# A change to a kernel

A Trainium2 kernel in raw Bass. Each change is traced through the code before it is run; then its result is given, and at the end why.

## The inputs

From the reference program:

~~~python
D_MODEL = 2048
BATCH = 1
SEQ = 256
DEPTH = 2
EPS = 1e-6
MLA_HEADS = 8
MLA_Q_RANK = 512
MLA_KV_RANK = 256
MLA_NOPE = 128
MLA_ROPE = 64
MLA_V = 128
MLA_OUT = MLA_HEADS * MLA_V
ROPE_BASE = 10000.0
Q_BLOCK = 128
SSD_HEADS = 8
SSD_HEAD_DIM = 64
SSD_GROUPS = 2
SSD_STATE = 128
SSD_CONV = 4
SSD_CHUNK = 128
SSD_INNER = SSD_HEADS * SSD_HEAD_DIM
SSD_CONV_DIM = SSD_INNER + 2 * SSD_GROUPS * SSD_STATE
GLA_HEADS = 4
GLA_HEAD_K = 64
GLA_HEAD_V = 128
GLA_GATE_RANK = 16
GLA_GATE_TAU = 16.0
GLA_CHUNK = 64
GLA_KD = GLA_HEADS * GLA_HEAD_K
GLA_VD = GLA_HEADS * GLA_HEAD_V
D_FF = 5632
FFN_CONV = 3
D_MIX = MLA_OUT + SSD_INNER + GLA_VD
IN_SIZES = (MLA_Q_RANK, MLA_KV_RANK, MLA_ROPE,
            SSD_INNER, SSD_CONV_DIM, SSD_HEADS,
            GLA_KD, GLA_KD, GLA_VD, GLA_GATE_RANK, GLA_VD)
D_IN = MLA_Q_RANK + MLA_KV_RANK + MLA_ROPE + SSD_INNER + SSD_CONV_DIM + SSD_HEADS + 2 * GLA_KD + 2 * GLA_VD + GLA_GATE_RANK
~~~

The reference program's inputs, by name, type and shape:

~~~text
x: float32 [1, 256, 2048]
attn_norm: float32 [2, 2048]
w_in: float32 [2, 2048, 3928]
mla_q_norm: float32 [2, 512]
mla_w_uq: float32 [2, 512, 1536]
mla_kv_norm: float32 [2, 256]
mla_w_ukv: float32 [2, 256, 2048]
ssd_conv_w: float32 [2, 4, 1024]
ssd_conv_b: float32 [2, 1024]
ssd_dt_bias: float32 [2, 8]
ssd_a_log: float32 [2, 8]
ssd_d: float32 [2, 8]
ssd_norm: float32 [2, 512]
gla_w_gk: float32 [2, 16, 256]
gla_b_gk: float32 [2, 256]
gla_norm: float32 [2, 128]
w_out: float32 [2, 2048, 2048]
ffn_norm: float32 [2, 2048]
ffn_w_gate: float32 [2, 2048, 5632]
ffn_w_up: float32 [2, 2048, 5632]
ffn_dw_w: float32 [2, 3, 5632]
ffn_dw_b: float32 [2, 5632]
ffn_w_down: float32 [2, 5632, 2048]
final_norm: float32 [2048]
~~~

## The kernel

This version passes the check below. Parts that the changes do not touch are left out, as marked.

~~~python
import numpy as np
import concourse.bass as bass
from concourse import mybir
from contextlib import ExitStack
F32 = mybir.dt.float32
F32R = mybir.dt.float32r
U8 = mybir.dt.uint8
ALU = mybir.AluOpType
ACT = mybir.ActivationFunctionType
AX = mybir.AxisListType
P = 128
D = 2048
T = 256
DEPTH = 2
EPS = 1e-6
KT = D // P
# ... lines 17 to 19 left out
SSD_H, SSD_P, SSD_TAPS, XBC = 8, 64, 4, 8
GLA_CH = 64
GLA_TAU = 16.0
LEVELS = 6
FT = 44
HALF = FT // 2
FTAPS = 3
# ... lines 27 to 29 left out
IN_TILES = 31
MIX_GLOW, MIX_DT = 64, 96
CHUNK = 16 * P
DOWN_KT = 11
DOWN_CHUNK = DOWN_KT * P
RAW, SPLIT = 2, 2
PIECES = 2
OFFSET = CHUNK // PIECES
WIDE = (CHUNK // 2, CHUNK // 2)
DOWN_KTS = (6, 5)
NARROW = (DOWN_KTS[0] * P, DOWN_KTS[1] * P)
N_MLA, N_OUT, N_OUT_MLA, CHUNKS = 31, 36, 44, 204
QUADS = CHUNKS // 4
Q_GATE = (13, 32)
Q_DOWN = (24, 43)
# ... lines 45 to 56 left out
        for piece in range(PIECES):
# ... lines 58 to 61 left out
    for half in range(2):
# ... lines 63 to 68 left out
TURN, TURNS = _turns()
HEAD_AT = {3 * h // 2: h for h in range(HEADS_MLA)}
C_UNUSED, C_FFN, C_QG, C_KVG, C_SSDG, C_DSK, C_GLAG, C_BGK = 0, 16, 32, 36, 38, 42, 46, 47
C_DTB, C_ALOG, C_CONV, C_CONVB, C_FW, C_FB, C_WGK = 49, 57, 65, 97, 105, 237, 281
NPAR = C_WGK + 256
K_ID, K_ONES, K_SWAP, K_TRI, K_COS, K_SIN, K_MASK = 0, 128, 256, 384, 512, 768, 1024
NCONST = K_MASK + 384
def build(nc, x_in, gains_in, params_in, consts_in, masks_in, front_in, out_in, gate_in, down_in, y_out):
    ctx = ExitStack()
    with ctx:
        def sb(name, shape, dt=F32, where=ctx):
            return where.enter_context(nc.sbuf_tensor(name, shape, dt))
        x = sb("x", [P, KT, T])
        raw = sb("raw", [P, RAW, CHUNK])
        w_hi = sb("w_hi", [P, SPLIT, CHUNK], F32R)
        w_lo = sb("w_lo", [P, SPLIT, CHUNK], F32R)
        par = sb("par", [P, NPAR])
        const = sb("const", [P, NCONST])
        gains = sb("gains", [P, (DEPTH + 1) * KT])
        masks = sb("masks", [P, LEVELS * P + 2 * T], U8)
        ssq = sb("ssq", [P, T])
        sqt = sb("sqt", [P, T])
        rstd = sb("rstd", [P, T])
# ... lines 92 to 103 left out
        with ExitStack() as first:
            h_hi = sb("h_hi", [P, KT, T], F32R, first)
            h_lo = sb("h_lo", [P, KT, T], F32R, first)
# ... lines 107 to 113 left out
        with ExitStack() as first:
            proj = sb("proj", [P, IN_TILES, T], F32, first)
            with ExitStack() as mixers:
                xc = sb("xc", [P, XBC, T], F32, mixers)
                e3 = sb("e3", [P, 3, 2 * T], F32, mixers)
                q3 = sb("q3", [P, 3, 2 * T], F32, mixers)
                kq = sb("kq", [P, 2, 2 * T], F32, mixers)
                attn = sb("attn", [P, 2, 4 * P], F32, mixers)
# ... lines 122 to 129 stand in the diff
            gs = sb("gs", [P, 2, T], F32, second)
            cv = sb("cv", [P, 2, T], F32, second)
            sl = sb("sl", [P, 2, T], F32, second)
            us = sb("us", [P, 2, T], F32, second)
            hv = sb("hv", [P, 2, T], F32, second)
# ... lines 135 to 142 left out
        bank = [ctx.enter_context(nc.psum_tensor(f"bank{i}", [P, 512], F32)) for i in range(8)]
        def scol(i, n=1):
            return small[:, i:i + n]
        def flat(ap):
            return ap.rearrange("p a t -> p (a t)")
# ... lines 148 to 159 left out
        ropet = proj[:, T_CQ + 1:T_CQ + 5, :]
# ... lines 161 to 164 left out
        sum_rstd = dsx[:, 0:T]
        o_sq = e3[:].rearrange("p a t -> p (a t)")[:, 0:1024].rearrange("p (a t) -> p a t", a=2)
        o_rstd = q3[:].rearrange("p a t -> p (a t)")[:, 0:1024].rearrange("p (a t) -> p a t", a=2)
# ... lines 168 to 174 stand in the diff
        s_params_free = sem("params_free")
        s_y_stored = sem("y_stored")
        s_eps_set = sem("eps_set")
        s_hi_ready = sem("hi_ready")
        s_lo_ready = sem("lo_ready")
        s_pieces_used = sem("pieces_used")
        s_x_ready = sem("x_ready")
        s_h_hi_ready = sem("h_hi_ready")
        s_h_ready = sem("h_ready")
        s_sq_ready = sem("sq_ready")
        s_ssq_added = sem("ssq_added")
        s_sums_ready = sem("sums_ready")
        s_rstd_log = sem("rstd_log")
        s_rstd_ready = sem("rstd_ready")
# ... lines 189 to 191 left out
        s_gate_step = sem("gate_step")
        s_gate_ready = sem("gate_ready")
        s_gate_silu = sem("gate_silu")
        s_hid_ready = sem("hid_ready")
        s_hid_hi_ready = sem("hid_hi_ready")
        s_hid_split = sem("hid_split")
# ... lines 198 to 249 left out
        s_vec_step = sem("vec_step")
# ... lines 251 to 276 left out
        s_gl_scan = sem("gl_scan")
        s_final_ready = sem("final_ready")
        s_passed_act = sem("passed_act")
# ... lines 280 to 289 stand in the diff
        s_gl_kqd = sem("gl_kqd")
# ... lines 291 to 297 stand in the diff
            if on_act != by_act:
                return
            copy = nc.scalar.copy if on_act else nc.vector.tensor_copy
            engine.wait_ge(s_pieces_used, (c0 + N_MLA + c) * PIECES + (piece + 1 + SPLIT * PIECES))
            for n, b in enumerate(mla_banks(c, piece)):
                source, two = bank[b][:, :], bank[b][:, :].rearrange("p (a t) -> p a t", a=2)
                if c == 0:
                    copy(qp[:, 2 * piece:2 * piece + 2, :], two).then_inc(bank_free[b], 1)
                elif c < 3:
                    at = 4 * (c - 1) + 2 * piece
                    copy(qn[:, at:at + 2, :], two).then_inc(bank_free[b], 1)
                elif c == 3:
                    at = 4 * piece + 2 * n
                    copy(kn[:, at:at + 2, :], two).then_inc(bank_free[b], 1)
                else:
                    copy(vv[:, n, piece * 512:piece * 512 + 512], source).then_inc(bank_free[b], 1)
        block = ctx.enter_context(nc.Block())
# ... lines 315 to 326 stand in the diff
                    for j in range(4):
                        load(front_in, L * 36 + i * 4 + j, c0 + i * 4 + j, j)
                with sp.Fori(0, 4) as i:
                    for j in range(4):
                        load(out_in, L * 16 + i * 4 + j, c0 + N_OUT + i * 4 + j, j)
                for half in range(2):
                    with sp.Fori(0, 11) as i:
                        for j in range(4):
# ... lines 335 to 361 stand in the diff
                nc.scalar.activation(h_hi[:, bass.ds(tile, 1), :], x[:, bass.ds(tile, 1), :], ACT.Copy,
                                     scale=gain).then_inc(s_h_hi_ready, 1)
                act.wait_ge(s_ssq_added, nth + 1)
                act.sem_inc(s_passed_act, 1)
                nc.scalar.activation(sqt[:], x[:, bass.ds(tile, 1), :].rearrange("p a t -> p (a t)"),
                                     ACT.Square).then_inc(s_sq_ready, 1)
            def token_rstd(nth):
                act.wait_ge(s_sums_ready, nth + 1)
# ... lines 370 to 381 stand in the diff
                c0, q0 = L * CHUNKS, L * QUADS
# ... lines 383 to 389 stand in the diff
                def head_weights(h):
                    act.wait_ge(s_masked, 8 * L + h + 1)
                    for qb, first, end in ((0, 0, P), (1, P, 3 * P)):
                        nc.scalar.activation(prob[:, h % 4, first:end], prob[:, h % 4, first:end], ACT.Exp, scale=SCALE,
                                             bias=scol(192 + 2 * h + qb), accum_out=scol(224 + 2 * h + qb)).then_inc(s_prob_ready, 1)
                def head_transposed(h):
# ... lines 396 to 398 left out
                    nc.scalar.copy(probt[:, h % 2, :], bank[6][:, 0:3 * P]).then_inc(s_probt_copied, 1)
                def head_out(h):
                    act.wait_ge(s_o_ready, 8 * L + h + 1)
# ... lines 402 to 407 stand in the diff
                    if s >= N_MLA:
                        mla_evac(act, True, L, c0, s - N_MLA, 1)
                    if s == 2:
                        act.wait_ge(s_params_loaded, 16 * (L + 1))
                        nc.scalar.activation(scol(64, 8), par[:, C_ALOG:C_ALOG + 8], ACT.Exp).then_inc(s_neg_a, 1)
# ... lines 413 to 465 left out
                    if s == 27:
                        for k in range(6):
                            act.wait_ge(s_mla_normed, 2 * L + (1 if k < 4 else 2))
                            nc.scalar.activation(cata_hi[:, k, :], proj[:, T_CQ + k, :], ACT.Copy,
                                                 scale=par[:, C_QG + k:C_QG + k + 1]).then_inc(s_mla_hi, 1)
# ... lines 471 to 485 left out
                    if s == 31:
# ... lines 487 to 489 left out
                        for k in range(4):
                            nc.scalar.activation(catb_hi[:, k, :], y_ssd[:, k, :], ACT.Copy,
                                                 scale=par[:, C_SSDG + k:C_SSDG + k + 1]).then_inc(s_y_hi, 1)
                    if s == 32:
                        act.wait_ge(s_gl_osum, L + 1)
                        for q in range(2):
                            nc.scalar.activation(o_rstd[:, q, :], bank[6 + q][:, :], ACT.Ln, bias=eps[:],
                                                 scale=1.0 / P).then_inc(s_gl_olog, 1)
                        act.wait_ge(s_gl_olog, 2 * (L + 1))
                        nc.scalar.activation(o_rstd, o_rstd, ACT.Exp, scale=-0.5).then_inc(s_gl_orstd, 1)
# ... lines 500 to 503 left out
                for k in range(2 * KT):
# ... lines 505 to 507 left out
                        head_transposed(HEAD_AT[k - 2])
                    if k - 3 in HEAD_AT:
                        head_out(HEAD_AT[k - 3])
# ... lines 511 to 535 stand in the diff
                            for piece in range(PIECES):
                                hi(quad * 4 + jj + 2, quad + (jj + 2) // 4, (jj + 2) % 4, piece, widths)
                        if half == 1 and jj % 2 == 1:
                            m = i * 4 + jj // 2
                            refresh(m, L * 2 * KT + KT + m, gains[:, bass.ds((L + 1) * KT + m, 1)])
                    act.sem_inc(s_passed_act, 1)
                    with act.Fori(0, 3) as i:
                        for jj in range(8):
                            down_chunk(i, jj, NARROW)
                    for jj in range(8):
                        down_chunk(3, jj, NARROW if jj < 6 else (WIDE if half == 0 else None))
            token_rstd(2 * DEPTH)
        @block.vector
# ... lines 549 to 557 stand in the diff
                dve.wait_ge(s_h_hi_ready, nth + 1)
                nc.vector.scalar_tensor_tensor(out=h_lo[:, at, :], in0=x[:, at, :], scalar=gain,
                                               in1=h_hi[:, at, :].bitcast(F32), op0=ALU.mult,
                                               op1=ALU.subtract).then_inc(s_h_ready, 1)
                dve.wait_ge(s_sq_ready, nth + 1)
                dve.wait_ge(s_ssq_added, nth + 1)
                nc.vector.tensor_tensor(ssq[:], ssq[:], sqt[:], ALU.add).then_inc(s_ssq_added, 1)
            nc.vector.memset(eps[:], EPS).then_inc(s_eps_set, 1)
            dve.sem_inc(s_lo_ready, RAW * PIECES)
            dve.sem_inc(s_params_free, 1)
# ... lines 568 to 590 stand in the diff
                def step(self, ins):
                    ins.then_inc(self.counted, 1)
# ... lines 593 to 595 left out
            with dve.Fori(0, DEPTH) as L:
                c0 = L * CHUNKS
# ... lines 598 to 604 left out
                def after_piece(chunk, piece):
                    dve.wait_ge(s_pieces_used, (c0 + chunk) * PIECES + (piece + 1 + SPLIT * PIECES))
# ... lines 607 to 612 left out
                def convolve(t):
                    for k in range(SSD_TAPS):
                        at = C_CONV + SSD_TAPS * t + SSD_TAPS - 1 - k
                        tap = par[:, at:at + 1]
# ... lines 617 to 686 left out
                def head_scores(h):
# ... lines 688 to 690 left out
                    row = prob[:, h % 4, :]
# ... lines 692 to 696 left out
                    nc.vector.tensor_scalar(scol(192 + 2 * h, 2), scol(208 + 2 * h, 2), -SCALE, None, ALU.mult).then_inc(s_masked, 1)
                def head_normalise(h):
                    dve.wait_ge(s_prob_ready, 16 * L + 2 * h + 2)
                    row = prob[:, h % 4, :]
                    step(nc.vector.reciprocal(scol(240 + 2 * (h % 4), 2), scol(224 + 2 * h, 2)))
                    settle()
                    step(nc.vector.tensor_scalar(row[:, 0:P], row[:, 0:P], scol(240 + 2 * (h % 4)), None, ALU.mult))
                    settle()
                    nc.vector.tensor_scalar(row[:, P:3 * P], row[:, P:3 * P], scol(241 + 2 * (h % 4)), None, ALU.mult).then_inc(s_prob_norm, 1)
                def head_out(h):
# ... lines 707 to 716 stand in the diff
                        mla_evac(dve, False, L, c0, s - N_MLA, 0)
                    ahead(s, 1)
                    if s >= N_MLA:
                        mla_evac(dve, False, L, c0, s - N_MLA, 1)
                    if 1 <= s <= 8:
                        convolve(s - 1)
                    if s == 2:
# ... lines 724 to 727 left out
                        nc.vector.scalar_tensor_tensor(out=scol(16, 16), in0=scol(0, 16), scalar=-1.0, in1=scol(0, 16),
                                                       op0=ALU.mult, op1=ALU.min).then_inc(s_dt_abs, 1)
                    if s == 3:
# ... lines 731 to 739 left out
                        nc.vector.tensor_tensor(dec[:].rearrange("p c h t -> p (c h) t"),
                                                scol(96, 16).unsqueeze(2).to_broadcast([P, 16, P]),
                                                tri.unsqueeze(1).to_broadcast([P, 16, P]), ALU.mult).then_inc(s_ta_ready, 1)
# ... lines 743 to 751 left out
                    if s == 9:
                        dve.wait_ge(s_gl_pre, L + 1)
                        for k in range(2):
                            step(nc.vector.tensor_scalar(g_raw[:, k * T:(k + 1) * T], bank[2][:, k * T:(k + 1) * T],
                                                         par[:, C_BGK + k:C_BGK + k + 1], None, ALU.add))
                        settle()
# ... lines 758 to 763 stand in the diff
                        settle()
                        nc.vector.tensor_tensor_scan(g_cum, keep, g_raw, 0.0, ALU.mult, ALU.add).then_inc(s_gl_scan, 1)
                        dve.wait_ge(s_gl_scan, L + 1)
                    if s == 11:
                        dve.wait_ge(s_xs_t, 3 * (L + 1))
                        for c in range(TP):
                            nc.vector.tensor_tensor(heads(xdt[:, c, :]), heads(bank[5 + c][:, :]),
                                                    scol(80 + 8 * c, 8).unsqueeze(2).to_broadcast([P, 8, SSD_P]),
                                                    ALU.mult).then_inc(s_xdt_ready, 1)
# ... lines 773 to 776 left out
                    if s == 12:
                        dve.wait_ge(s_ds_exp, L + 1)
                        dve.wait_ge(s_xdt_ready, 2 * (L + 1))
                        nc.vector.tensor_tensor(heads(dsx[:]), heads(xdt[:, 0, :]),
                                                scol(128, 8).unsqueeze(2).to_broadcast([P, 8, SSD_P]), ALU.mult).then_inc(s_dsx_ready, 1)
                        dve.wait_ge(s_seg_exp, 2 * (L + 1))
                        for c in range(TP):
                            for g in range(2):
                                nc.vector.tensor_tensor(dec[:, c, 4 * g:4 * g + 4, :], dec[:, c, 4 * g:4 * g + 4, :],
                                                        gm[:, 2 * c + g:2 * c + g + 1, :].to_broadcast([P, 4, P]),
                                                        ALU.mult).then_inc(s_m_ready, 1)
                    if s == 13:
                        dve.wait_ge(s_ea_exp, 2 * (L + 1))
                        for g in range(2):
                            nc.vector.tensor_tensor(cea[:, 4 * g:4 * g + 4, :], cea[:, 4 * g:4 * g + 4, :],
                                                    xc[:, 6 + g:7 + g, P:T].to_broadcast([P, 4, P]), ALU.mult).then_inc(s_cea_ready, 1)
                        level_distances(0)
                    if s == 14:
                        g_v = g_cum.rearrange("p (n b) -> p n b", b=GLA_CH)
                        step(nc.vector.tensor_tensor(kq[:, 0, :].rearrange("p (n b) -> p n b", b=GLA_CH),
                                                     g_v[:, :, GLA_CH - 1:GLA_CH].to_broadcast([P, 8, GLA_CH]), g_v, ALU.subtract))
                        step(nc.vector.tensor_copy(kq[:, 1, :], g_cum))
                        settle()
                        dve.sem_inc(s_gl_kqd, 1)
                        nc.vector.memset(attn[:], 0.0).then_inc(s_gl_zero, 1)
                    if s == 16:
# ... lines 803 to 809 left out
                        dve.sem_inc(s_y_skip, 1)
# ... lines 811 to 905 left out
                for k in range(2 * KT):
# ... lines 907 to 916 left out
                    nc.vector.tensor_tensor(x[:, m, :], x[:, m, :], bank[b][:, 0:T], ALU.add).then_inc(bank_free[b], 1)
                    if k >= KT - 4:
                        dve.wait_ge(bank_free[b], L * TURNS[b] + (TURN["out", k] + 2))
                    if k == KT:
                        dve.wait_ge(s_ssq_zeroed, 2 * L + 1)
                    if k >= KT:
                        dve.sem_inc(s_x_ready, 1)
                    ahead(N_OUT + k // 2, k % 2)
# ... lines 925 to 966 stand in the diff
                        dve.wait_ge(s_ssq_zeroed, 2 * L + 2)
                    def down_chunk(i, jj, widths):
                        chunk = c0 + Q_DOWN[half] * 4 + i * 8 + jj
                        if widths:
                            lo(chunk + 2, jj + 2, 0, widths)
                        if jj % 2 == 1:
                            b, m = jj // 2, i * 4 + jj // 2
                            dve.wait_ge(s_pieces_used, chunk * PIECES + (PIECES + SPLIT * PIECES))
                            xt = x[:, bass.ds(m, 1), :].rearrange("p a t -> p (a t)")
                            nc.vector.tensor_tensor(xt, xt, bank[b][:, 0:T], ALU.add).then_inc(bank_free[b], 1)
                        if widths:
                            lo(chunk + 2, jj + 2, 1, widths)
                        if jj % 2 == 1 and half == 1:
                            dve.wait_ge(bank_free[b], L * TURNS[b] + i + (TURN["down", half, b] + 2))
                            dve.sem_inc(s_x_ready, 1)
                            refresh(m, L * 2 * KT + KT + m, gains[:, bass.ds((L + 1) * KT + m, 1)])
                    dve.sem_inc(s_passed_dve, 1)
# ... lines 984 to 988 left out
                    if half == 0:
                        for b in range(4):
                            dve.wait_ge(bank_free[b], L * TURNS[b] + (TURN["down", 0, b] + 5))
            dve.wait_ge(s_rstd_ready, 2 * DEPTH + 1)
            dve.sem_inc(s_passed_dve, 1)
            with dve.Fori(0, KT) as m:
                xt = x[:, bass.ds(m, 1), :].rearrange("p a t -> p (a t)")
                nc.vector.scalar_tensor_tensor(out=xt, in0=xt, scalar=gains[:, bass.ds(DEPTH * KT + m, 1)],
                                               in1=rstd[:], op0=ALU.mult, op1=ALU.mult).then_inc(s_final_ready, 1)
# ... lines 998 to 1004 stand in the diff
                nc.tensor.matmul(out, w_high, rhs_lo, start=False, stop=False)
                return nc.tensor.matmul(out, w_low, rhs_hi, start=False, stop=last)
            def piece_ready(chunk, piece):
                pe.wait_ge(s_lo_ready, chunk * PIECES + (piece + 1 + RAW * PIECES))
            def unit(j, piece, u, n=P):
                at = slice(OFFSET * piece + u * n, OFFSET * piece + (u + 1) * n)
                return w_hi[:, j % SPLIT, at], w_lo[:, j % SPLIT, at]
# ... lines 1012 to 1030 stand in the diff
                    for piece in range(PIECES):
                        piece_ready(c0 + N_MLA + c, piece)
                        for n, b in enumerate(mla_banks(c, piece)):
                            pe.wait_ge(bank_free[b], L * TURNS[b] + (TURN["mla", c, piece, b] + 1))
                            if c < 3:
                                for a in range(2):
                                    for k in range(4):
                                        last = three(bank[b][:, a * T:(a + 1) * T], unit(j, piece, 4 * a + k),
# ... lines 1039 to 1044 left out
                            else:
                                at = slice(n * P, n * P + P)
# ... lines 1047 to 1052 left out
                def gla_level(e):
                    for q in range(2):
# ... lines 1055 to 1058 left out
                        for n in range(4):
                            at = slice(n * P, (n + 1) * P)
# ... lines 1061 to 1085 left out
                def head_values(h):
                    pe.wait_ge(s_probt_copied, 8 * L + h + 1)
                    if h >= 1:
                        pe.wait_ge(s_o_lo, 8 * L + h)
                    pt, v = probt[:, h % 2, :], vv[:, :, h * P:(h + 1) * P]
                    nc.tensor.matmul(bank[7][:, 0:P], v[:, 0, :], pt[:, 0:P], start=True, stop=True)
# ... lines 1092 to 1097 stand in the diff
                        pe.sem_inc(s_passed_pe, 1)
                        for c in range(TP):
                            last = nc.tensor.transpose(bank[4][:, 8 * c:8 * c + 8], mix[MIX_DT:MIX_DT + 8, c * P:(c + 1) * P],
# ... lines 1101 to 1192 left out
                    if s == 30:
# ... lines 1194 to 1200 left out
                        for q in range(2):
                            rows = slice(64 * q, 64 * q + 64)
                            for hp in range(2):
                                head = 2 * hp + q
                                for c in range(TP):
# ... lines 1206 to 1208 left out
                                    for n in (2 * c, 2 * c + 1):
                                        if n == 0:
                                            continue
                                        at = slice(hp * T + n * 64, hp * T + (n + 1) * 64)
# ... lines 1213 to 1222 left out
                    if s == 33:
                        for b in range(2):
                            pe.wait_ge(bank_free[b], L * TURNS[b] + (TURN["mla", 0, b, b] + 2))
                        pe.wait_ge(s_gl_olog, 2 * (L + 1))
                        for b in range(2):
                            for k in range(2):
# ... lines 1229 to 1235 stand in the diff
                        mla_chunk(s - N_MLA)
                for b in range(4):
                    pe.wait_ge(bank_free[b], L * TURNS[b] + (TURN["out", b] + 1))
# ... lines 1239 to 1241 left out
                for k in range(2 * KT):
# ... lines 1243 to 1251 left out
                    if k == KT:
                        pe.wait_ge(s_o_lo, 8 * (L + 1))
                    chunk, piece = N_OUT + k // 2, k % 2
                    rhs_hi, rhs_lo = (catb_hi, catb_lo) if k < KT else (cata_hi, cata_lo)
                    piece_ready(c0 + chunk, piece)
                    pe.wait_ge(bank_free[k % 4], L * TURNS[k % 4] + (TURN["out", k] + 1))
# ... lines 1258 to 1271 stand in the diff
                        for jj in range(8):
                            b, part, j = jj // 2, jj % 2, jj % 4
                            for piece in range(PIECES):
                                piece_ready(c0 + Q_DOWN[half] * 4 + i * 8 + jj, piece)
                                if part == 0 and piece == 0:
                                    pe.wait_ge(bank_free[b], L * TURNS[b] + i + (TURN["down", half, b] + 1))
# ... lines 1278 to 1281 left out
                                last.then_inc(s_pieces_used, 1)
# ... lines 1283 to 1289 left out
def kernel(**inputs):
# ... lines 1291 to 1295 left out
    at = lambda start, n: order.extend(range(start, start + n))
    at(1344, 1024); at(2888, 512); at(2376, 256); at(2632, 256); at(0, 512); at(512, 256); at(832, 512); at(3416, 512)
    front, outw, gate, down, params = [], [], [], [], []
# ... lines 1299 to 1347 left out
    masks = np.zeros((P, LEVELS * P + 2 * T), f)
# ... lines 1349 to 1353 left out
    gains = np.concatenate([_cols(a["attn_norm"][l]) for l in range(DEPTH)] + [_cols(a["final_norm"])], 1)
# ... lines 1355 to 1373 left out
~~~

## The check

Each version is built for the chip and then run in the instruction-level simulator with its race detector on. The run must end, and the outputs must be finite and agree with the reference within bounds. A version can fail by a data race, a semaphore race, a deadlock, NaN or inf, wrong values, a read of memory that it has not written, or a refusal by the build. The simulator fills memory that was never written with NaN and refuses most reads of bytes that still belong to an earlier tile.

## Change 1, to the kernel above

~~~diff
--- before.py
+++ after.py
@@ -122,8 +122,8 @@
                 gm = sb("gm", [P, 4, P], F32, mixers)
                 dsx = sb("dsx", [P, SSD_H * SSD_P], F32, mixers)
             with ExitStack() as start:
-                x_g = sb("x_g", [P, KT, T], F32, start)
                 x_sq = sb("x_sq", [P, KT, T], F32, start)
+                masks_raw = sb("masks_raw", [P, LEVELS * P + 2 * T], F32, start)
         with ExitStack() as second:
             hid_hi = sb("hid_hi", [P, HALF, T], F32R, second)
             hid_lo = sb("hid_lo", [P, HALF, T], F32R, second)
@@ -168,7 +168,7 @@
         o_y = attn
         def sem(name):
             return ctx.enter_context(nc.semaphore(name))
-        s_x_loaded = [sem("x_loaded0"), sem("x_loaded1")]
+        s_x_loaded = [sem(f"x_loaded{i}") for i in range(4)]
         s_consts_loaded = sem("consts_loaded")
         s_masks_set = sem("masks_set")
         s_params_loaded = sem("params_loaded")
@@ -280,10 +280,9 @@
         s_passed_dve = sem("passed_dve")
         s_passed_pe = sem("passed_pe")
         s_gains_loaded = sem("gains_loaded")
-        s_start_sq = sem("start_sq")
-        s_start_xg = sem("start_xg")
+        s_start_sum = sem("start_sum")
+        s_masks_loaded = sem("masks_loaded")
         s_start_hi = sem("start_hi")
-        s_start_lo = sem("start_lo")
         s_in_taken = sem("in_taken")
         s_y_skip = sem("y_skip")
         s_gl_kq = sem("gl_kq")
@@ -291,7 +290,7 @@
         s_gl_kd = sem("gl_kd")
         s_gl_qe = sem("gl_qe")
         s_ssq_zeroed = sem("ssq_zeroed")
-        raw_landed = [sem(f"raw_landed{i}") for i in range(RAW)]
+        raw_landed = [sem(f"raw_landed{i}") for i in range(RAW * PIECES)]
         bank_free = [sem(f"bank_free{i}") for i in range(4)]
         def mla_evac(engine, on_act, L, c0, c, piece):
             by_act = {0: False, 1: True, 2: True, 3: piece == 0, 4: piece == 1}[c]
@@ -315,12 +314,16 @@
         @block.sync
         def _(sp):
             sp.dma_start(gains[:], gains_in).then_inc(s_gains_loaded, 16)
-            for k in range(2):
-                sp.dma_start(x[:, 8 * k:8 * k + 8, :], x_in[:, 8 * k:8 * k + 8, :]).then_inc(s_x_loaded[k], 16)
-            def load(source, row, chunk, j, width=CHUNK):
-                sp.wait_ge(s_lo_ready, chunk * PIECES + PIECES)
-                sp.dma_start(raw[:, j % RAW, 0:width],
-                             source[bass.ds(row, 1), :, :].rearrange("a p n -> p (a n)")).then_inc(raw_landed[j % RAW], 16)
+            for k in range(4):
+                at = slice(4 * k, 4 * k + 4)
+                sp.dma_start(x[:, at, :], x_in[:, at, :]).then_inc(s_x_loaded[k], 16)
+            def load(source, row, chunk, j, widths=WIDE, pieces=range(PIECES)):
+                for piece in pieces:
+                    sp.wait_ge(s_lo_ready, chunk * PIECES + (piece + 1))
+                    first, n = widths[0] * piece, widths[piece]
+                    sp.dma_start(raw[:, j % RAW, OFFSET * piece:OFFSET * piece + n],
+                                 source[bass.ds(row, 1), :, first:first + n].rearrange("a p n -> p (a n)")
+                                 ).then_inc(raw_landed[PIECES * (j % RAW) + piece], 16)
             with sp.Fori(0, DEPTH) as L:
                 c0 = L * CHUNKS
                 with sp.Fori(0, 9) as i:
@@ -335,27 +338,36 @@
                             load(gate_in, L * 88 + half * 44 + i * 4 + j, c0 + Q_GATE[half] * 4 + i * 4 + j, j)
                     with sp.Fori(0, 8) as i:
                         for j in range(4):
-                            load(down_in, L * 64 + half * 32 + i * 4 + j, c0 + Q_DOWN[half] * 4 + i * 4 + j, j, DOWN_CHUNK)
+                            load(down_in, L * 64 + half * 32 + i * 4 + j, c0 + Q_DOWN[half] * 4 + i * 4 + j, j, NARROW)
             for k in range(4):
                 sp.wait_ge(s_final_ready, 4 * k + 4)
                 sp.dma_start(y_out[:, 4 * k:4 * k + 4, :], x[:, 4 * k:4 * k + 4, :]).then_inc(s_y_stored, 16)
             sp.wait_ge(s_y_stored, 64)
         @block.gpsimd
         def _(pool):
+            for k in range(4):
+                at = slice(4 * k, 4 * k + 4)
+                pool.wait_ge(s_x_loaded[k], 16)
+                nc.gpsimd.tensor_tensor(x_sq[:, at, :], x[:, at, :], x[:, at, :], ALU.mult).then_inc(s_start_sum, 1)
             pool.dma_start(const[:], consts_in).then_inc(s_consts_loaded, 16)
-            pool.dma_start(proj[:, 0:5, :].rearrange("p a t -> p (a t)"), masks_in).then_inc(s_consts_loaded, 16)
+            pool.dma_start(masks_raw[:], masks_in).then_inc(s_masks_loaded, 16)
+            for k, n in enumerate((8, 4, 2)):
+                pool.wait_ge(s_start_sum, 4 + k)
+                nc.gpsimd.tensor_tensor(x_sq[:, 0:n, :], x_sq[:, 0:n, :], x_sq[:, n:2 * n, :], ALU.add).then_inc(s_start_sum, 1)
+            pool.wait_ge(s_start_sum, 7)
+            nc.gpsimd.tensor_tensor(ssq[:], x_sq[:, 0, :], x_sq[:, 1, :], ALU.add).then_inc(s_ssq_added, 1)
+            pool.wait_ge(s_masks_loaded, 16)
+            nc.gpsimd.tensor_copy(masks[:], masks_raw[:]).then_inc(s_masks_set, 1)
             with pool.Fori(0, DEPTH) as L:
                 pool.wait_ge(s_params_free, L + 1)
                 pool.dma_start(par[:], params_in[bass.ds(L, 1), :, :].rearrange("a p n -> p (a n)")).then_inc(s_params_loaded, 16)
         @block.scalar
         def _(act):
             def hi(chunk, quad, j, piece, widths=WIDE):
-                if piece == 0:
-                    act.wait_ge(raw_landed[j % RAW], quad * 32 + 16 * (j // RAW + 1))
+                act.wait_ge(raw_landed[PIECES * (j % RAW) + piece], quad * 32 + 16 * (j // RAW + 1))
                 act.wait_ge(s_pieces_used, chunk * PIECES + (piece + 1))
-                n, at = widths[piece], widths[0] * piece
-                nc.scalar.copy(w_hi[:, j % SPLIT, OFFSET * piece:OFFSET * piece + n],
-                               raw[:, j % RAW, at:at + n]).then_inc(s_hi_ready, 1)
+                slot = slice(OFFSET * piece, OFFSET * piece + widths[piece])
+                nc.scalar.copy(w_hi[:, j % SPLIT, slot], raw[:, j % RAW, slot]).then_inc(s_hi_ready, 1)
             def refresh(tile, nth, gain):
                 act.wait_ge(s_x_ready, nth + 1)
                 act.sem_inc(s_passed_act, 1)
@@ -370,12 +382,11 @@
                 nc.scalar.activation(rstd[:], bank[4][:, 0:T], ACT.Ln, bias=eps[:], scale=1.0 / D).then_inc(s_rstd_log, 1)
                 act.wait_ge(s_rstd_log, nth + 1)
                 nc.scalar.activation(rstd[:], rstd[:], ACT.Exp, scale=-0.5).then_inc(s_rstd_ready, 1)
-            for k in range(2):
-                at = slice(8 * k, 8 * k + 8)
-                act.wait_ge(s_x_loaded[k], 16)
-                nc.scalar.activation(x_sq[:, at, :], x[:, at, :], ACT.Square).then_inc(s_start_sq, 1)
-                act.wait_ge(s_start_xg, k + 1)
-                nc.scalar.copy(h_hi[:, at, :], x_g[:, at, :]).then_inc(s_start_hi, 1)
+            act.wait_ge(s_gains_loaded, 16)
+            for k in range(KT):
+                if k % 4 == 0:
+                    act.wait_ge(s_x_loaded[k // 4], 16)
+                nc.scalar.activation(h_hi[:, k, :], x[:, k, :], ACT.Copy, scale=gains[:, k:k + 1]).then_inc(s_start_hi, 1)
             act.wait_ge(s_eps_set, 1)
             act.sem_inc(s_passed_act, 1)
             with act.Fori(0, DEPTH) as L:
@@ -383,7 +394,6 @@
                 for s in range(2):
                     for piece in range(PIECES):
                         hi(c0 + s, q0, s, piece)
-                token_rstd(L * 2)
                 def ahead(s, piece):
                     s += 2
                     hi(c0 + s, q0 + s // 4, s % 4, piece)
@@ -402,6 +412,8 @@
                     nc.scalar.copy(cata_hi[:, h, :], bank[7][:, 0:T]).then_inc(s_o_hi, 1)
                 for s in range(N_OUT):
                     ahead(s, 0)
+                    if s == 0:
+                        token_rstd(L * 2)
                     if s >= N_MLA:
                         mla_evac(act, True, L, c0, s - N_MLA, 0)
                     ahead(s, 1)
@@ -511,25 +523,39 @@
                     ahead(N_OUT + k // 2, k % 2)
                     if k >= KT:
                         refresh(k - KT, L * 2 * KT + k - KT, par[:, C_FFN + k - KT:C_FFN + k - KT + 1])
-                token_rstd(L * 2 + 1)
                 for half in range(2):
-                    def gate_chunk(i, j, widths):
+                    def gate_hi(i, j, piece, widths=WIDE):
                         quad = q0 + Q_GATE[half] + i
-                        f, nth = j // 2, L * FT + (half * HALF + j // 2) + i * 2
-                        for piece in range(PIECES):
-                            hi(quad * 4 + j + 2, quad + (j + 2) // 4, (j + 2) % 4, piece, widths)
-                        if j % 2 == 0:
-                            act.wait_ge(s_gate_ready, nth + 1)
-                            nc.scalar.activation(sl[:, f, :], cv[:, f, :], ACT.Silu).then_inc(s_gate_silu, 1)
-                        else:
-                            act.wait_ge(s_hid_ready, nth + 1)
-                            nc.scalar.copy(hid_hi[:, bass.ds(i * 2 + f, 1), :], hv[:, f:f + 1, :]).then_inc(s_hid_hi_ready, 1)
+                        hi(quad * 4 + j + 2, quad + (j + 2) // 4, (j + 2) % 4, piece, widths)
+                    def gate_silu(i, f):
+                        act.wait_ge(s_gate_ready, L * FT + (half * HALF + f + 1) + i * 2)
+                        nc.scalar.activation(sl[:, f % 2, :], cv[:, f % 2, :], ACT.Silu).then_inc(s_gate_silu, 1)
+                    def hidden_hi(i, f):
+                        act.wait_ge(s_hid_ready, L * FT + (half * HALF + f + 1) + i * 2)
+                        nc.scalar.copy(hid_hi[:, bass.ds(i * 2 + f, 1), :], hv[:, f % 2:f % 2 + 1, :]).then_inc(s_hid_hi_ready, 1)
+                    gate_hi(0, 0, 0)
+                    if half == 0:
+                        token_rstd(L * 2 + 1)
+                    gate_hi(0, 0, 1)
+                    gate_hi(0, 1, 0)
                     act.sem_inc(s_passed_act, 1)
                     with act.Fori(0, 10) as i:
-                        for j in range(4):
-                            gate_chunk(i, j, WIDE)
-                    for j in range(4):
-                        gate_chunk(10, j, WIDE if j < 2 else NARROW)
+                        for f in range(2):
+                            gate_silu(i, f)
+                            gate_hi(i, 2 * f + 1, 1)
+                            gate_hi(i, 2 * f + 2, 0)
+                            gate_hi(i, 2 * f + 2, 1)
+                            hidden_hi(i, f)
+                            gate_hi(i, 2 * f + 3, 0)
+                    gate_silu(10, 0)
+                    gate_hi(10, 1, 1)
+                    gate_hi(10, 2, 0, NARROW)
+                    gate_hi(10, 2, 1, NARROW)
+                    hidden_hi(10, 0)
+                    gate_hi(10, 3, 0, NARROW)
+                    gate_silu(10, 1)
+                    gate_hi(10, 3, 1, NARROW)
+                    hidden_hi(10, 1)
                     def down_chunk(i, jj, widths):
                         quad = q0 + Q_DOWN[half] + i * 2
                         if widths:
@@ -549,9 +575,8 @@
         def _(dve):
             def lo(chunk, j, piece, widths=WIDE):
                 dve.wait_ge(s_hi_ready, chunk * PIECES + (piece + 1))
-                n, at = widths[piece], widths[0] * piece
-                slot = slice(OFFSET * piece, OFFSET * piece + n)
-                nc.vector.tensor_tensor(w_lo[:, j % SPLIT, slot], raw[:, j % RAW, at:at + n],
+                slot = slice(OFFSET * piece, OFFSET * piece + widths[piece])
+                nc.vector.tensor_tensor(w_lo[:, j % SPLIT, slot], raw[:, j % RAW, slot],
                                         w_hi[:, j % SPLIT, slot].bitcast(F32), ALU.subtract).then_inc(s_lo_ready, 1)
             def refresh(tile, nth, gain):
                 at = bass.ds(tile, 1)
@@ -568,23 +593,11 @@
             for b in range(4):
                 dve.sem_inc(bank_free[b], 1)
             dve.wait_ge(s_gains_loaded, 16)
-            for k in range(2):
-                at = slice(8 * k, 8 * k + 8)
-                dve.wait_ge(s_x_loaded[k], 16)
-                nc.vector.tensor_tensor(x_g[:, at, :], x[:, at, :], gains[:, at].unsqueeze(2).to_broadcast([P, 8, T]),
-                                        ALU.mult).then_inc(s_start_xg, 1)
-            for k in range(2):
-                at = slice(8 * k, 8 * k + 8)
+            for k in range(KT):
                 dve.wait_ge(s_start_hi, k + 1)
-                nc.vector.tensor_tensor(h_lo[:, at, :], x_g[:, at, :], h_hi[:, at, :].bitcast(F32),
-                                        ALU.subtract).then_inc(s_start_lo, 1)
-            dve.wait_ge(s_start_lo, 2)
-            dve.sem_inc(s_h_ready, 1)
-            dve.wait_ge(s_start_sq, 2)
-            nc.vector.tensor_reduce(ssq[:], x_sq[:].rearrange("p k t -> p t k"), AX.X, ALU.add).then_inc(s_ssq_added, 1)
-            dve.wait_ge(s_consts_loaded, 32)
-            nc.vector.tensor_copy(masks[:], flat(proj[:, 0:5, :])).then_inc(s_masks_set, 1)
-            dve.wait_ge(s_masks_set, 1)
+                nc.vector.scalar_tensor_tensor(out=h_lo[:, k, :], in0=x[:, k, :], scalar=gains[:, k:k + 1],
+                                               in1=h_hi[:, k, :].bitcast(F32), op0=ALU.mult,
+                                               op1=ALU.subtract).then_inc(s_h_ready, 1)
             class Steps:
                 def __init__(self, counted, before):
                     self.counted, self.before, self.n = counted, before, 0
@@ -707,10 +720,11 @@
                     dve.wait_ge(s_o_hi, 8 * L + h + 1)
                     nc.vector.tensor_tensor(cata_lo[:, h, :], bank[7][:, 0:T], cata_hi[:, h, :].bitcast(F32),
                                             ALU.subtract).then_inc(s_o_lo, 1)
-                dve.wait_ge(s_rstd_ready, 2 * L + 1)
                 dve.wait_ge(s_params_loaded, 16 * (L + 1))
                 for s in range(N_OUT):
                     ahead(s, 0)
+                    if s == 0:
+                        dve.wait_ge(s_rstd_ready, 2 * L + 1)
                     if s < N_MLA:
                         take(s)
                     else:
@@ -758,6 +772,7 @@
                         nc.vector.scalar_tensor_tensor(out=g_neg, in0=g_raw, scalar=-1.0, in1=g_raw,
                                                        op0=ALU.mult, op1=ALU.min).then_inc(s_gl_neg, 1)
                     if s == 10:
+                        dve.wait_ge(s_masks_set, 1)
                         dve.wait_ge(s_gl_log, L + 1)
                         step(nc.vector.scalar_tensor_tensor(out=g_raw, in0=g_raw, scalar=0.0, in1=g_neg,
                                                             op0=ALU.min, op1=ALU.subtract))
@@ -925,42 +940,66 @@
                     if k >= KT:
                         refresh(m, L * 2 * KT + m, par[:, C_FFN + m:C_FFN + m + 1])
                 assert vec.n == VEC_STEPS, vec.n
-                dve.wait_ge(s_rstd_ready, 2 * L + 2)
-                nc.vector.memset(ssq[:], 0.0).then_inc(s_ssq_zeroed, 1)
                 for half in range(2):
-                    def gate_chunk(i, j, widths):
-                        chunk = c0 + Q_GATE[half] * 4 + i * 4 + j
-                        f, ft, nth = j // 2, i * 2 + (half * HALF + j // 2), L * FT + (half * HALF + j // 2) + i * 2
-                        lo(chunk + 2, j + 2, 0, widths)
-                        dve.wait_ge(s_pieces_used, chunk * PIECES + (PIECES + SPLIT * PIECES))
+                    def gate_lo(i, j, piece, widths=WIDE):
+                        lo(c0 + (Q_GATE[half] * 4 + j + 2) + i * 4, j + 2, piece, widths)
+                    def gate_take(i, j):
+                        b, f = j % 4, j // 2 % 2
+                        dve.wait_ge(s_pieces_used, (c0 + (Q_GATE[half] * 4 + j + 1 + SPLIT) + i * 4) * PIECES)
                         to = gs if j % 2 == 0 else us
-                        nc.vector.tensor_tensor(to[:, f, :], bank[j][:, 0:T], rstd[:], ALU.mult).then_inc(bank_free[j], 1)
-                        lo(chunk + 2, j + 2, 1, widths)
-                        dve.wait_ge(bank_free[j], L * TURNS[j] + i + (TURN["gate", half, j] + 2))
-                        if j % 2 == 0:
-                            for k in range(FTAPS):
-                                tap = par[:, bass.ds(ft * FTAPS + (C_FW + FTAPS - 1 - k), 1)]
-                                if k == 0:
-                                    nc.vector.tensor_scalar(cv[:, f, :], gs[:, f, :], tap, par[:, bass.ds(ft + C_FB, 1)],
-                                                            ALU.mult, ALU.add).then_inc(s_gate_step, 1)
-                                else:
-                                    dve.wait_ge(s_gate_step, nth * 2 + k)
-                                    nc.vector.scalar_tensor_tensor(
-                                        out=cv[:, f, k:T], in0=gs[:, f, 0:T - k], scalar=tap, in1=cv[:, f, k:T],
-                                        op0=ALU.mult, op1=ALU.add).then_inc(s_gate_step if k < 2 else s_gate_ready, 1)
-                        else:
-                            dve.wait_ge(s_gate_silu, nth + 1)
-                            nc.vector.tensor_tensor(hv[:, f, :], us[:, f, :], sl[:, f, :], ALU.mult).then_inc(s_hid_ready, 1)
-                            dve.wait_ge(s_hid_hi_ready, nth + 1)
-                            at = bass.ds(i * 2 + f, 1)
-                            nc.vector.tensor_tensor(hid_lo[:, at, :], hv[:, f:f + 1, :], hid_hi[:, at, :].bitcast(F32),
-                                                    ALU.subtract).then_inc(s_hid_split, 1)
+                        nc.vector.tensor_tensor(to[:, f, :], bank[b][:, 0:T], rstd[:], ALU.mult).then_inc(bank_free[b], 1)
+                    def gate_taken(i, j):
+                        dve.wait_ge(bank_free[j % 4], L * TURNS[j % 4] + (TURN["gate", half, j % 4] + j // 4 + 2) + i)
+                    def convolve_gate(i, f):
+                        gate_taken(i, 2 * f)
+                        ft, nth, f = i * 2 + (half * HALF + f), L * FT + (half * HALF + f) + i * 2, f % 2
+                        for k in range(FTAPS):
+                            tap = par[:, bass.ds(ft * FTAPS + (C_FW + FTAPS - 1 - k), 1)]
+                            if k == 0:
+                                nc.vector.tensor_scalar(cv[:, f, :], gs[:, f, :], tap, par[:, bass.ds(ft + C_FB, 1)],
+                                                        ALU.mult, ALU.add).then_inc(s_gate_step, 1)
+                            else:
+                                dve.wait_ge(s_gate_step, nth * 2 + k)
+                                nc.vector.scalar_tensor_tensor(
+                                    out=cv[:, f, k:T], in0=gs[:, f, 0:T - k], scalar=tap, in1=cv[:, f, k:T],
+                                    op0=ALU.mult, op1=ALU.add).then_inc(s_gate_step if k < 2 else s_gate_ready, 1)
+                    def hidden(i, f):
+                        gate_taken(i, 2 * f + 1)
+                        dve.wait_ge(s_gate_silu, L * FT + (half * HALF + f + 1) + i * 2)
+                        nc.vector.tensor_tensor(hv[:, f % 2, :], us[:, f % 2, :], sl[:, f % 2, :], ALU.mult).then_inc(s_hid_ready, 1)
+                    def hidden_lo(i, f):
+                        dve.wait_ge(s_hid_hi_ready, L * FT + (half * HALF + f + 1) + i * 2)
+                        at = bass.ds(i * 2 + f, 1)
+                        nc.vector.tensor_tensor(hid_lo[:, at, :], hv[:, f % 2:f % 2 + 1, :], hid_hi[:, at, :].bitcast(F32),
+                                                ALU.subtract).then_inc(s_hid_split, 1)
+                    def gate_turn(i, f, widths):
+                        gate_lo(i, 2 * f + 2, 0, widths)
+                        gate_take(i, 2 * f + 2)
+                        hidden(i, f)
+                        gate_lo(i, 2 * f + 2, 1, widths)
+                        convolve_gate(i, f + 1)
+                        hidden_lo(i, f)
+                        gate_lo(i, 2 * f + 3, 0, widths)
+                        gate_take(i, 2 * f + 3)
+                        gate_lo(i, 2 * f + 3, 1, widths)
+                    gate_lo(0, 0, 0)
+                    if half == 0:
+                        dve.wait_ge(s_rstd_ready, 2 * L + 2)
+                    gate_take(0, 0)
+                    gate_lo(0, 0, 1)
+                    convolve_gate(0, 0)
+                    gate_lo(0, 1, 0)
+                    gate_take(0, 1)
+                    gate_lo(0, 1, 1)
+                    if half == 0:
+                        nc.vector.memset(ssq[:], 0.0).then_inc(s_ssq_zeroed, 1)
                     dve.sem_inc(s_passed_dve, 1)
                     with dve.Fori(0, 10) as i:
-                        for j in range(4):
-                            gate_chunk(i, j, WIDE)
-                    for j in range(4):
-                        gate_chunk(10, j, WIDE if j < 2 else NARROW)
+                        for f in range(2):
+                            gate_turn(i, f, WIDE)
+                    gate_turn(10, 0, NARROW)
+                    hidden(10, 1)
+                    hidden_lo(10, 1)
                     if half == 1:
                         dve.wait_ge(s_gate_ready, (L + 1) * FT)
                         dve.sem_inc(s_params_free, 1)
@@ -998,7 +1037,6 @@
         @block.tensor
         def _(pe):
             pe.sem_inc(s_pieces_used, SPLIT * PIECES)
-            pe.wait_ge(s_consts_loaded, 32)
             def three(out, w, rhs_hi, rhs_lo, first, last):
                 w_high, w_low = w
                 nc.tensor.matmul(out, w_high, rhs_hi, start=first, stop=False)
@@ -1012,19 +1050,19 @@
             def norm_sums(nth):
                 pe.wait_ge(s_ssq_added, nth + 1)
                 nc.tensor.matmul(bank[4][:, 0:T], ones, ssq[:], start=True, stop=True).then_inc(s_sums_ready, 1)
-            def wide_tile(chunk, j, b, rhs_hi, rhs_lo, uses):
+            def wide_tile(chunk, j, b, uses, normed=None):
                 for piece in range(PIECES):
                     piece_ready(chunk, piece)
+                    if normed is not None:
+                        pe.wait_ge(s_h_ready, normed + 8 * (piece + 1))
                     if piece == 0:
                         pe.wait_ge(bank_free[b], uses)
                     for u in range(8):
                         k = 8 * piece + u
-                        last = three(bank[b][:, 0:T], unit(j, piece, u), rhs_hi[:, k, :], rhs_lo[:, k, :], k == 0, k == KT - 1)
+                        last = three(bank[b][:, 0:T], unit(j, piece, u), h_hi[:, k, :], h_lo[:, k, :], k == 0, k == KT - 1)
                     last.then_inc(s_pieces_used, 1)
             with pe.Fori(0, DEPTH) as L:
                 c0 = L * CHUNKS
-                norm_sums(L * 2 * KT)
-                pe.wait_ge(s_h_ready, L * 2 * KT + 1)
                 mix = proj[:, T_MIX, :]
                 def mla_chunk(c):
                     j = (N_MLA + c) % 4
@@ -1092,6 +1130,9 @@
                     nc.tensor.matmul(bank[7][:, P:T], v[:, 0, :], pt[:, P:2 * P], start=True, stop=False)
                     nc.tensor.matmul(bank[7][:, P:T], v[:, 1, :], pt[:, 2 * P:3 * P], start=False, stop=True).then_inc(s_o_ready, 1)
                 for s in range(N_OUT):
+                    if s == 1:
+                        pe.wait_ge(s_consts_loaded, 16)
+                        norm_sums(L * 2 * KT)
                     if s == 2:
                         pe.wait_ge(s_in_taken, IN_TILES * L + 1)
                         pe.wait_ge(s_rstd_ready, 2 * L + 1)
@@ -1229,7 +1270,7 @@
                                 last = nc.tensor.matmul(bank[6 + b][:, k * T:(k + 1) * T], swap, qp[:, 2 * b + k, :], start=True, stop=True)
                             last.then_inc(s_rope_swapped, 1)
                     if s < N_MLA:
-                        wide_tile(c0 + s, s, s % 2, h_hi, h_lo, L * TURNS[s % 2] + (TURN["in", s] + 1))
+                        wide_tile(c0 + s, s, s % 2, L * TURNS[s % 2] + (TURN["in", s] + 1), L * 2 * KT if s == 0 else None)
                     else:
                         if s == N_MLA:
                             pe.wait_ge(s_mla_split, 6 * (L + 1))
@@ -1258,14 +1299,20 @@
                     for u in range(8):
                         last = three(bank[k % 4][:, 0:T], unit(chunk, piece, u), rhs_hi[:, u, :], rhs_lo[:, u, :], u == 0, u == 7)
                     last.then_inc(s_pieces_used, 1)
-                norm_sums(L * 2 * KT + KT)
-                pe.wait_ge(s_h_ready, L * 2 * KT + KT + 1)
                 for half in range(2):
+                    def gate_tile(i, j, normed=None):
+                        wide_tile(c0 + (Q_GATE[half] * 4 + j) + i * 4, j, j % 4,
+                                  L * TURNS[j % 4] + (TURN["gate", half, j % 4] + j // 4 + 1) + i, normed)
+                    gate_tile(0, 0, L * 2 * KT + KT if half == 0 else None)
+                    if half == 0:
+                        norm_sums(L * 2 * KT + KT)
+                    gate_tile(0, 1)
                     pe.sem_inc(s_passed_pe, 1)
-                    with pe.Fori(0, 11) as i:
-                        for j in range(4):
-                            wide_tile(c0 + Q_GATE[half] * 4 + i * 4 + j, j, j, h_hi, h_lo,
-                                      L * TURNS[j] + i + (TURN["gate", half, j] + 1))
+                    with pe.Fori(0, 10) as i:
+                        for j in range(2, 6):
+                            gate_tile(i, j)
+                    gate_tile(10, 2)
+                    gate_tile(10, 3)
                     pe.wait_ge(s_hid_split, L * FT + (half + 1) * HALF)
                     pe.sem_inc(s_passed_pe, 1)
                     with pe.Fori(0, 4) as i:
~~~

### Trace

1. Hunks in order.
   - `start`: `x_g` goes and `masks_raw` comes, laid over the mixers.
   - Semaphores: `s_x_loaded` has 4, `raw_landed` has 4, `s_start_sum` and `s_masks_loaded` are new, and `s_start_sq/xg/lo` go.
   - SP: x loads in four parts, weights load per piece.
   - Pool: squares, tree sum into `ssq`, masks copy.
   - ACT: `hi` waits per piece, `h_hi` is formed per tile, `token_rstd` moves later, the gate phase is reordered.
   - DVE: `lo` slots, per-tile `h_lo`, later rstd wait, `s_masks_set` wait at s == 10, gate phase pipelined, ssq memset moved.
   - PE: consts wait and `norm_sums` move behind the first tile, `s_h_ready` is waited per piece, the gate loop is rotated.

2. Space and semaphores. `start` held 32 KiB. It now holds 16384 + 1280*4 = 21504 bytes, so it shrinks. Semaphores change by +2 +2 +2 -3 = +3. The total has left-out lines, but the shown list is well below the 256 that the Trainium skill's overview gives.

3. Weight loads. Does SP overwrite raw too early? For chunk c piece p it waits `s_lo_ready >= 2c+p+1`. DVE seeds 4, and lo of chunk c-2 piece p makes the count 4+2(c-2)+p+1 = 2c+p+1. Exact. Landing: slot 0 piece 0 gets 16 from j=0 and 16 from j=2 of each quad, 32 per quad, and `hi` waits quad*32+16 or +32. A slot-piece has only one DMA in flight, because the next needs lo, which needs hi, which needs the landing. This meets the DMA page's warning on sharing a semaphore.

4. Narrow widths. (768, 640): the source starts at 0 and 768, and raw starts at 0 and 1024. `hi` and `lo` both read `slot` at `OFFSET*piece`, so reader and writer agree. 768+640 = 1408, the chunk width.

5. Start sum. Pool squares four blocks, each after `s_x_loaded[k] >= 16`, giving `s_start_sum` 4. The adds wait 4, 5, 6 and the last waits 7. The GPSIMD page's warning concerns partitions of another core; here each add stays on its own partitions and is also waited for. `s_ssq_added` becomes 1, which `norm_sums(0)` (nth+1 = 1) and the first refresh expect. All operands are in SBUF, so Pool may access them.

6. h. ACT writes `h_hi[k]` after gains and x; DVE waits `s_start_hi >= k+1`, then writes `h_lo[k]`, giving 16 on `s_h_ready`. PE waits 0+8 and 0+16 at L=0. FFN waits 16+8 and 16+16; 16 refreshes bring 32. L=1 waits 40 and 48, and the count reaches 48. The refresh order is 0..15 in both places, so the half waits cover the tiles that the pieces read.

7. Does the later rstd deadlock? PE runs tile 0 (lo of chunk 0 done before the loop), then at s == 1 waits consts 16 and runs `norm_sums`. ACT first does `ahead(0,0)`: pieces_used >= 5, met by 4 plus tile 0's first piece; then `token_rstd`. DVE does `ahead(0,0)`, which needs only that hi, then waits rstd before `take(0)`. No cycle. Const readers on DVE follow rstd, which follows PE's consts wait. Bank 4 is written before s == 2's transposes, and those wait `s_rstd_ready`.

8. Memory under `start`. Taking the printed allocation order, x_sq covers xc, e3 and the head of q3; masks_raw at 16384..21504 covers the rest of q3 and the first 1024 bytes of kq. x_sq's last read ends before `s_ssq_added`, hence before rstd, hence before `convolve(0)`. masks_raw is read until `s_masks_set`, which DVE awaits at s == 10. Printed writers among the mixers: kq at s == 14, `o_rstd` at s == 32, perhaps `level_distances(0)` (body left out) at s == 13, all later. `g_raw` and `g_neg` are written at s == 9; their aliases are left out, so that place stays unproved. `keep` is first read by the scan, after the wait. Old masks staging in proj is gone with its waits, and nothing else printed needed `s_consts_loaded` 32.

9. Gate sequence. lo pieces run (0,0),(0,1),(1,0),(1,1), then (2f+2,·),(2f+3,·): sequential. hi runs (0,0),(0,1),(1,0), then (1,1),(2,0),(2,1),(3,0) and so on, also sequential. At i=9, f=1 hi ends with (9,5,0), that is (10,1,0), and (10,1,1) follows. NARROW starts at (10,2) on both engines. PE runs j=0,1, then 2..5 ten times, then (10,2),(10,3): 44 tiles, as SP loads.

10. Gate deadlock test, trip 0. ACT's silu(0) needs convolve(0), done in DVE's prologue after take(0). DVE's lo(1,1) needs hi(1,1), next after that silu. DVE lo(2,0), take(2), hidden(0) need hi(2,0) and silu(0); ACT then gives hi(2,1), waits hid_ready, does hidden_hi(0), hi(3,0). DVE does convolve(1), hidden_lo(0), lo(3,0), take(3), lo(3,1); the last needs ACT's silu(1), already fed by convolve(1). The tail matches: hi(10,3,0), silu(10,1), hi(10,3,1). PE chunk j needs gate_lo of j-2, always earlier. No cycle.

11. Gate counts. take(i,j) waits (chunk+3)*2 = chunk*2+6, exactly PE's two pieces plus the seed 4. Banks: j=4 has turn TURN+1+i, the same as j=0 of i+1. convolve covers 0, then 1..20, then 21; hidden and hidden_lo cover 0..21. gate_step waits nth*2+1 and +2 against two increments per tile.

12. Gate hazards. cv[0] is rewritten by convolve(2) after hidden(0) waited silu(0). sl[0] is rewritten by silu(2) after ACT's hidden_hi(0) waited hid_ready(0), so DVE's read is done. us[0] is rewritten by take(5), after hidden_lo(0) waited hid_hi_ready(0). gs[0] is rewritten by take(4), after hidden(0) waited silu(0), which follows the whole convolution. hv[0] is rewritten by hidden(2) behind hidden_lo(0) on VectorE's strict FIFO, with a completed later DVE instruction awaited between them.

13. FFN rstd. PE runs gate (0,0) into bank 0, then norm_sums into bank 4 after 17 ssq additions. ACT's gate_hi(0,0,0) needs only the first piece. The ssq memset sits behind rstd_ready 2L+2, so PE has read ssq; the half-1 wait for `s_ssq_zeroed` 2L+2 still stands.

14. Forecast: counts, order and overlays close. The riskiest new access is masks_raw under q3/kq, closed for the printed writers by `dve.wait_ge(s_masks_set, 1)`; the residual is the hidden home of `g_raw`, where a data race would come first. A pass is expected.

Verdict before the run: it passes the check (chance of passing: 77 in 100).

### Result

The version passed the check.

## Why change 1 passed

A near version failed with a data race:

~~~text
RaceCondition: Single-core race (core 0)
READ(masks) without proper synchronization with prior op WRITE(masks) which is Pool instruction #16, but this READ is only synchronized with Pool instructions through #15.
Prior Instruction I-714 :  PL TensorCopy wait:S[masks_loaded]>=16 out=[dt.uint8@masks_set:[[1280, 128], [1, 1280]]] in=[dt.float32@masks_raw_set:[[1280, 128], [1, 1280]]]  update:S[masks_set]++1
[cut]
~~~

From that version to this one:

~~~diff
--- before.py
+++ after.py
@@ -773,4 +773,5 @@
                                                        op0=ALU.mult, op1=ALU.min).then_inc(s_gl_neg, 1)
                     if s == 10:
+                        dve.wait_ge(s_masks_set, 1)
                         dve.wait_ge(s_gl_log, L + 1)
                         step(nc.vector.scalar_tensor_tensor(out=g_raw, in0=g_raw, scalar=0.0, in1=g_neg,
@@ -807,5 +808,4 @@
                         level_distances(0)
                     if s == 14:
-                        dve.wait_ge(s_masks_set, 1)
                         g_v = g_cum.rearrange("p (n b) -> p n b", b=GLA_CH)
                         step(nc.vector.tensor_tensor(kq[:, 0, :].rearrange("p (n b) -> p n b", b=GLA_CH),
~~~

The easiest place to break is the mask table. Change 1 moves its conversion to Pool, `nc.gpsimd.tensor_copy(masks[:], masks_raw[:]).then_inc(s_masks_set, 1)`, and removes DVE's own copy with its `dve.wait_ge(s_masks_set, 1)` before the layer loop. From then on only a semaphore orders DVE's reads of `masks` after Pool's write.

The deciding rule comes from the message, and the overview skill page agrees that engines run in parallel and synchronise only through semaphores: the reader must be synchronised with the writer's engine through the writing instruction, directly or through other engines' waits. In the passing version that wait opens the `s == 10` block, ahead of the scan that takes `keep`.

The near version waited only at `s == 14`. Its message names Pool instruction #16, the TensorCopy that updates `masks_set`, and says the read was synchronised only through #15, which is likely the `ssq` sum that reaches DVE through the rstd chain. The reading instruction is cut; it is likely the scan at `s == 10` through `keep`, whose definition is not printed. `level_distances(0)` at `s == 13` also precedes the old wait, but its body is left out.

The same wait also puts `kq` and the other later writers over `masks_raw` after Pool's read. A chip run of the near version was not run; an early read there could take old bytes.

The trace in hindsight. The forecast was right. Step 8 decided it: it placed the masks wait before the scan and noted that "`keep` is first read by the scan, after the wait", which is the read that the near version likely left open. Its opening on the writers of `g_raw` and `g_neg` at `s == 9` rested on left-out alias lines; the pass settles that for the checker, as it does the unseen body of `level_distances`. Step 14 named the overlay of `masks_raw` as the riskiest access, while the near version failed on `masks` itself, closed by the same line.

To carry over. When a table's preparation moves from the consuming engine to another one, find the first read of the table, under any alias, and check that a wait that covers the new writer's instruction stands before it; a wait that reaches only that engine's earlier instructions does not cover it.
